# A change to a kernel

A Trainium2 kernel in raw Bass. Each change is traced through the code before it is run; then its result is given, and at the end why.

## The inputs

From the reference program:

~~~python
D_MODEL = 1024
BATCH = 1
SEQ = 512
DEPTH = 1
DEC_BATCH = 8
DEC_SEQ = 4
PAST_LEN = 4096
PAGE_SIZE = 128
N_HEADS_M = 4
HEAD_DIM_M = 256
D_MLSTM = N_HEADS_M * HEAD_DIM_M
MLSTM_CHUNK = 64
POOL_WINDOWS = (2, 4, 8, 16)
N_POOL_GROUPS = 4
POOL_GROUP_DIM = 128
D_POOL = N_POOL_GROUPS * POOL_GROUP_DIM
POOL_BUF = 15
N_EXPERTS = 16
N_EXPERT_GROUPS = 4
EXPERTS_PER_GROUP = N_EXPERTS // N_EXPERT_GROUPS
TOP_K = 2
D_EXPERT = 512
N_IN = 4 * D_MLSTM + 2 * N_HEADS_M + D_POOL + 2 * D_MODEL
ALPHA = (2 * DEPTH) ** 0.25
BETA = (8 * DEPTH) ** -0.25
LN_EPS = 1e-5
kernel_name = "xlstm_pool_moe_hybrid_step"
_drawn_inputs = setup_inputs
def setup_inputs(seed: int = 0) -> dict:
    key = jax.random.key(seed)
    ks = jax.random.split(key, 24)
    nrm = jax.random.normal
    H, dh = N_HEADS_M, HEAD_DIM_M
    forget_bias = jnp.linspace(3.0, 6.0, H)[None, :] + 0.1 * nrm(ks[7], (DEPTH, H))
    input_bias = 0.1 * nrm(ks[8], (DEPTH, H))
    return {
        "x_prompt": nrm(ks[0], (BATCH, SEQ, D_MODEL), jnp.float32),
        "x_sample": nrm(ks[1], (DEC_BATCH, DEC_SEQ, D_MODEL), jnp.float32),
        "state_C": nrm(ks[2], (DEPTH, DEC_BATCH, H, dh, dh), jnp.float32) * dh ** -0.5,
        "state_n": 0.5 * nrm(ks[3], (DEPTH, DEC_BATCH, H, dh), jnp.float32),
        "state_m": 0.5 * nrm(ks[4], (DEPTH, DEC_BATCH, H), jnp.float32),
        "state_pool": nrm(ks[5], (DEPTH, DEC_BATCH, POOL_BUF, D_POOL), jnp.float32),
        "w_in": nrm(ks[6], (DEPTH, D_MODEL, N_IN), jnp.float32) * D_MODEL ** -0.5,
        "b_gate": jnp.concatenate([input_bias, forget_bias], axis=-1).astype(jnp.float32),
        "hn_gain": 1.0 + 0.02 * nrm(ks[9], (DEPTH, H, dh), jnp.float32),
        "w_pool": nrm(ks[10], (DEPTH, N_POOL_GROUPS, POOL_GROUP_DIM, POOL_GROUP_DIM), jnp.float32) * POOL_GROUP_DIM ** -0.5,
        "pool_scale": 1.0 + 0.1 * nrm(ks[11], (DEPTH, D_POOL), jnp.float32),
        "w_proj_a": nrm(ks[12], (DEPTH, D_MLSTM, D_MODEL), jnp.float32) * D_MLSTM ** -0.5,
        "w_proj_b": nrm(ks[13], (DEPTH, D_POOL, D_MODEL), jnp.float32) * D_POOL ** -0.5,
        "w_out": nrm(ks[14], (DEPTH, D_MODEL, D_MODEL), jnp.float32) * (BETA * D_MODEL ** -0.5),
        "ln1_g": 1.0 + 0.02 * nrm(ks[15], (DEPTH, D_MODEL), jnp.float32),
        "ln1_b": 0.02 * nrm(ks[16], (DEPTH, D_MODEL), jnp.float32),
        "ln2_g": 1.0 + 0.02 * nrm(ks[17], (DEPTH, D_MODEL), jnp.float32),
        "ln2_b": 0.02 * nrm(ks[18], (DEPTH, D_MODEL), jnp.float32),
        "w_router": nrm(ks[19], (D_MODEL, N_EXPERTS), jnp.float32) * D_MODEL ** -0.5,
        "b_router": 0.01 * nrm(ks[20], (N_EXPERTS,), jnp.float32),
        "w_e_gate": nrm(ks[21], (DEPTH, N_EXPERTS, D_MODEL, D_EXPERT), jnp.float32) * D_MODEL ** -0.5,
        "w_e_up": nrm(ks[22], (DEPTH, N_EXPERTS, D_MODEL, D_EXPERT), jnp.float32) * D_MODEL ** -0.5,
        "w_e_down": nrm(ks[23], (DEPTH, N_EXPERTS, D_EXPERT, D_MODEL), jnp.float32) * (BETA * D_EXPERT ** -0.5),
    }
def setup_inputs(seed=0):
    import zlib
    import numpy as np
    out = dict(_drawn_inputs(seed))
    spreads = {}
    factors = {}
    for name, (base, spread) in spreads.items():
        noise = np.random.default_rng([zlib.crc32(name.encode()), seed]).standard_normal(out[name].shape)
        drawn = base * np.exp(spread * noise) if base else spread * noise
        out[name] = __import__('jax').numpy.asarray(drawn.astype(out[name].dtype))
    for name, factor in factors.items():
        out[name] = (out[name] * factor).astype(out[name].dtype)
    return out
~~~

## The kernel

This version passes the check below. Parts that the changes do not touch are left out, as marked.

~~~python
from contextlib import ExitStack
import concourse.bass as bass
from concourse import mybir
ALU = mybir.AluOpType
ACT = mybir.ActivationFunctionType
F32 = mybir.dt.float32
F32R = mybir.dt.float32r
BF16 = mybir.dt.bfloat16
I32 = mybir.dt.int32
U32 = mybir.dt.uint32
AX = mybir.AxisListType
P = 128
DM = 1024
SEQ, DB, DT = 512, 8, 4
NS = DB * DT
N = SEQ + NS
PT = SEQ // P
NT = PT + 1
HALF = N // 2
H, DH = 4, 256
NG, GD, BUF = 4, 128, 15
NE, EG, DE = 16, 4, 512
KT = DM // P
VW = DH + 2
ALPHA = 2.0 ** 0.25
# ... lines 26 to 29 left out
ROWS = [P] * PT + [NS]
# ... lines 31 to 43 left out
def _wide_order():
# ... lines 45 to 59 left out
    order += [("XT", NT - 1)]
    return {unit: i for i, unit in enumerate(order)}
Z = _wide_order()
J_WO = Z["WO", 0]
T_COL, T_SIL, T_N, T_HEAD, T_POOL, T_PREV, T_POUT, T_NOUT, T_LOGIT, T_POS = (
# ... lines 65 to 71 stand in the diff
        self.sem, self.base, self.count, self.per, self.turn = sem, 0, 0, 0, 0
    def value(self):
        return self.turn * self.per + (self.base + self.count) if self.per else self.base + self.count
    def mark(self, ins):
        ins.then_inc(self.sem, 1)
# ... lines 77 to 80 left out
    def end(self, turns):
        assert self.count == self.per, (self.count, self.per)
        self.base, self.count, self.per, self.turn = self.base + self.per * turns, 0, 0, 0
def build(nc, consts, x_prompt, x_sample, state_C, state_n, state_m, state_pool, w_in, b_gate, hn_gain, w_pool,
          pool_scale, w_proj_a, w_proj_b, w_out, ln1_g, ln1_b, ln2_g, ln2_b, w_router, b_router, w_e_gate, w_e_up,
          w_e_down, y_prompt, y_sample, C_prompt, n_prompt, m_prompt, pool_prompt, C_sample, n_sample, m_sample,
          pool_sample):
    ctx = ExitStack()
    sems = {}
    def sem(name):
# ... lines 91 to 96 stand in the diff
    cursor = [at0]
    WIDTH = {F32: 4, F32R: 4, BF16: 2, I32: 4, U32: 4}
    def place(name, shape, dt, offset):
        return nc.alloc_sbuf_tensor_at(name, shape, dt, offset=offset)
# ... lines 101 to 105 left out
    def keep(name, shape, dt=F32):
        t = place(name, shape, dt, cursor[0])
        cursor[0] += size(shape, dt)
        return t
# ... lines 110 to 113 left out
    def lay(start, end, *items):
        out = []
        for name, shape, dt in items:
            out.append(place(name, shape, dt, start))
            start += size(shape, dt)
        assert start <= end, (items[-1][0], start - end)
        return out
# ... lines 121 to 130 left out
    seq4 = keep("seq4", [P, 2])
    rep4 = keep("rep4", [H, 3, P])
    wm = keep("wm", [P, H, 2])
    gain = keep("gain", [P, KT])
    pscale = keep("pscale", [P, NG])
# ... lines 136 to 143 stand in the diff
    den = keep("den", [P, 2, NT])
    hst = keep("hst", [P, NT, 6])
    hmv = keep("hmv", [P, NT, 2])
    hve = keep("hve", [P, NT])
    hrs = keep("hrs", [P, NT])
# ... lines 149 to 159 left out
    XW = KT * N + 96
    r_xt = region(2 * XW * 4)
    r_ht = region(KT * N * 4)
    r1 = region(73088)
    end = cursor[0]
    assert end <= limit, (end - limit)
    r_moe = r1 + 31744
    XT_END, HT_END = r_xt + 2 * XW * 4, r1
    x_hi, x_lo = lay(r_xt, XT_END, ("x_hi", [P, XW], F32R), ("x_lo", [P, XW], F32R))
    (ht,) = lay(r_ht, HT_END, ("ht", [P, KT, N], F32))
    (xn,) = lay(r1, end, ("xn", [P, NT, DM], F32))
    li, lf, bcum, g_r, m_r, mt, nm, em = lay(r_ht, HT_END, *[(f"row_{n}", [H, N], F32) for n in
                                             ("li", "lf", "b", "g", "m", "mt", "nm", "em")])
    w_r = lf
# ... lines 174 to 182 stand in the diff
    r_sg = r1 + 13568 + size([P, NT, VW])
    sg0, sg1, sg2, sg3, wp, spn = lay(
        r_sg, r_moe, ("sg0", [P, N], F32), ("sg1", [P, N], F32), ("sg2", [P, N], F32), ("sg3", [P, N], F32),
        ("wp", [P, NG, GD], F32), ("spn", [DB * BUF, NG * GD], F32))
    sga, sgb = lay(r_moe, end, ("sga", [P, N], F32), ("sgb", [P, N], F32))
# ... lines 188 to 201 left out
    x1, lng, lnb = lay(r_xt, XT_END, ("x1", [P, NT, DM], F32), ("lng", [P, DM], F32), ("lnb", [P, DM], F32))
# ... lines 203 to 211 left out
    rsm, rk, before_b, ones_b, gates_ab, dest_f, dx, cnt_v, ovf, incl, obase, zero16, idx_f, ovx, tok_bf, dest_i, idx_i, idx_c, ctl = lay(
# ... lines 213 to 218 left out
    xg0, xg1, xgh0, xgh1, xgl0, xgl1, gs, hs, ys0, ys1, oh2 = lay(
        r_moe, end, ("xg0", [P, DM], F32), ("xg1", [P, DM], F32), ("xgh0", [P, KT, P], F32R),
        ("xgh1", [P, KT, P], F32R), ("xgl0", [P, KT, P], F32R), ("xgl1", [P, KT, P], F32R), ("gs", [P, DE], F32),
        ("hs", [P, DE], F32), ("ys0", [P, DM], F32), ("ys1", [P, DM], F32), ("oh2", [P, 2, NT, P], BF16))
    lg, pr, tmp_r, sel, gate, pos = lay(
# ... lines 224 to 229 stand in the diff
    def expert_slot(n):
        s = n % EXPERT_SLOTS
        return (split_hi[:, s, :], split_lo[:, s, :]) if s < SPLIT_SLOTS else (last_hi[:], last_lo[:])
    ya_rows = place("ya_rows", [P, PT, DM], F32, at_hi)
# ... lines 234 to 237 left out
    psum = ctx.enter_context(nc.psum_tensor("psum", [P, 8, 512], F32))
# ... lines 239 to 244 left out
    def narrow(j):
        return psum[:, 4 + j % 2, :]
    def halves(j):
        return wide(j)[:, :, 0:HALF]
    id_in, cst_in, par_in, gate_in, wg_in, nn_in, spn_in, wp_in, x1in, ln_in, wr_in = (
        sem(n) for n in (
            "id_in", "cst_in", "par_in", "gate_in", "wg_in", "nn_in", "spn_in", "wp_in", "x1in", "ln_in", "wr_in"))
# ... lines 252 to 257 stand in the diff
    z_done, t_done, h_done = sem("z_done"), sem("t_done"), sem("h_done")
    z_free = [sem("z_free0"), sem("z_free1")]
    t_free = [sem("t_free0"), sem("t_free1")]
    h_free = [sem(f"h_free{i}") for i in range(4)]
    x_done, x_lo_ok = sem("x_done"), sem("x_lo_ok")
    x_hi_ok, wgh_ok, wgl_ok, wgz_ok = (sem(n) for n in ("x_hi_ok", "wgh_ok", "wgl_ok", "wgz_ok"))
    dve, act, pool = sem("dve_step"), sem("act_step"), sem("pool_step")
# ... lines 265 to 273 stand in the diff
                         "gl_ok", ))
    mt2_ok, mix_ok, mxh_ok, mxl_ok = (
        sem(n) for n in ("mt2_ok", "mix_ok", "mxh_ok", "mxl_ok"))
    lv_ok, lr_ok, x1_out, x1_ok = (sem(n) for n in ("lv_ok", "lr_ok", "x1_out", "x1_ok"))
    sh_ok, se_ok, sel_ok, slot_ok, oh_ok, ix_done, idx_ok, xa_ok, bf_ok = (
        sem(n) for n in ("sh_ok", "se_ok", "sel_ok", "slot_ok", "oh_ok", "ix_done", "idx_ok", "xa_ok", "bf_ok"))
    xt_done, xgh_ok, xgl_ok, w_used, sig_ok, hs_ok, hi_done, hth_ok, htl_ok, ya_ok, yd_ok, y_out = (
        sem(n) for n in ("xt_done", "xgh_ok", "xgl_ok", "w_used", "sig_ok", "hs_ok", "hi_done", "hth_ok",
                         "htl_ok", "ya_ok", "yd_ok", "y_out"))
    g_in = [sem("g_in0"), sem("g_in1")]
    ys_out = [sem("ys_out0"), sem("ys_out1")]
    oh2_ok, ix2_done, ix2_ok, held_ok = (sem(n) for n in ("oh2_ok", "ix2_done", "ix2_ok", "held_ok"))
    y15_out, last_out = sem("y15_out"), sem("last_out")
    ya_in = [sem(f"ya_in{i}") for i in range(NT)]
    yb_in = [sem(f"yb_in{i}") for i in range(NT)]
    xal_ok, dve_tail = sem("xal_ok"), sem("dve_tail")
    dg_ok, xa2_ok, pc_ok, pf_ok = (sem(n) for n in ("dg_ok", "xa2_ok", "pc_ok", "pf_ok"))
    v2_ok, r2_ok, n2_ok, bias_out = (sem(n) for n in ("v2_ok", "r2_ok", "n2_ok", "bias_out"))
# ... lines 292 to 294 left out
    def z_evacuated(eng, j):
        eng.wait_ge(z_free[j % 2], j // 2 + 1)
    def t_room(eng, j):
        if j >= 2:
            eng.wait_ge(t_free[j % 2], j // 2)
# ... lines 300 to 311 stand in the diff
    def h_evac(eng, h, n):
        eng.wait_ge(state_free(n), states_before(h, n) + 1)
# ... lines 314 to 330 left out
    def dense_split_hi(eng, c):
        eng.wait_ge(raw_in[c % RAW_SLOTS], 16 * (c // RAW_SLOTS + 1))
        if c >= SPLIT_SLOTS:
            eng.wait_ge(z_done, chunk_end(c - SPLIT_SLOTS) + 1)
        nc.scalar.copy(split_hi[:, c % SPLIT_SLOTS, :], raw[:, c % RAW_SLOTS, :]).then_inc(w_hi, 1)
# ... lines 336 to 356 left out
    whole = lambda c: slice(c * P, (c + 1) * P)
# ... lines 358 to 360 left out
    def _(sp):
        def load_chunk(c, src, k=KT):
# ... lines 363 to 365 left out
            dst = raw[:, s, :].rearrange("p (k n) -> p k n", k=k)
            sp.dma_start(dst, src).then_inc(raw_in[s], 16)
        def win(col_, n=256):
            return w_in[0][:, col_:col_ + n].rearrange("(k p) n -> p k n", p=P)
        def load_state(h):
# ... lines 371 to 379 stand in the diff
                sp.dma_start(C_sample[0][:, h, dt * P:(dt + 1) * P, :].rearrange("b p e -> p b e"),
                             cb[:, :, dt, 0:DH]).then_inc(c_out, 16)
# ... lines 382 to 393 left out
        def dense_chunk(c):
            if c < C_O:
                src = win((c % 3) * DM + (c // 3) * DH)
            elif c < C_U:
                src = win(3 * DM + 256 * (c - C_O))
            elif c < C_O3:
                src = win(u0 + 256 * (c - C_U))
            else:
                src = (win(3 * DM + 768), win(g0), win(g0 + DM))[c - C_O3]
# ... lines 403 to 405 left out
        for h in range(H):
            dense_chunk(3 * h + 8)
            if h == 0:
                with nc.allow_non_contiguous_dma(reason="one number for each head and sequence"):
# ... lines 410 to 416 stand in the diff
                store_sample_state(h)
# ... lines 418 to 424 left out
        sp.wait_ge(t_done, T_HEAD + 4 * T_PER_HEAD - 1)
# ... lines 426 to 429 left out
        w_a = w_proj_a[0].rearrange("(k p) n -> p k n", p=P)
# ... lines 431 to 439 stand in the diff
        load_chunk(C_PB + 1, w_b[:, :, 512:1024], k=4)
# ... lines 441 to 449 left out
        sp.wait_ge(z_done, J_WO)
        sp.wait_ge(y_out, 32)
        sp.wait_ge(y15_out, 16)
        for i in range(PT):
            sp.dma_start(x1[:, i, :], x_prompt[0, i * P:(i + 1) * P, :]).then_inc(x1in, 16)
        sp.dma_start(x1[0:NS, PT, :], x_sample.rearrange("b t d -> (b t) d")).then_inc(x1in, 16)
        sp.dma_start(lng[:], ln1_g[0].partition_broadcast(P)).then_inc(ln_in, 16)
        sp.dma_start(lnb[:], ln1_b[0].partition_broadcast(P)).then_inc(ln_in, 16)
        def expert_chunk(slot, n_wait, wt, e, half):
            if n_wait is not None:
                sp.wait_ge(w_lo, n_wait)
            if wt is w_e_down:
                dst = raw2[:, slot, :].rearrange("p (k n) -> p k n", k=2)
                src = wt[0][bass.ds(e, 1)].rearrange("o (p k) n -> p (o k) n", p=P)[:, 2 * half:2 * half + 2, :]
            else:
                dst = raw2[:, slot, :].rearrange("p (k n) -> p k n", k=4)
                src = wt[0][bass.ds(e, 1)].rearrange("o (p k) n -> p (o k) n", p=P)[:, 4 * half:4 * half + 4, :]
            sp.dma_start(dst, src).then_inc(raw2_in[slot], 16)
# ... lines 468 to 471 left out
        for n in range(2):
# ... lines 473 to 484 stand in the diff
                                            (w_e_gate, 0), (w_e_gate, 1))):
# ... lines 486 to 507 left out
        sp.wait_ge(n_out, 64)
# ... lines 509 to 512 left out
    def _(pl):
# ... lines 514 to 516 left out
        with nc.allow_non_contiguous_dma(reason="eight gate columns and small parameters"):
# ... lines 518 to 528 left out
        for b in range(0, XTRA, 4):
            pl.dma_start(y_slots[(NE + b) * P:(NE + b + 4) * P, :].rearrange("(b p) d -> p b d", p=P),
                         x_hi[:, 0:4 * DM].bitcast(F32).rearrange("p (b d) -> p b d", b=4)).then_inc(y_out, 16)
        pl.dma_start(y_slots[(NE - 1) * P:NE * P, :], x_hi[:, 0:DM].bitcast(F32)).then_inc(y15_out, 16)
        for h in range(H):
            pl.wait_ge(var_ok, h + 1)
            nc.gpsimd.tensor_tensor(hrs[:], hve[:], minus_half, ALU.pow).then_inc(rstd_ok, 1)
# ... lines 536 to 554 left out
            pl.dma_start(y_slots[e * P:(e + 1) * P, :], ys[e % 2][:]).then_inc(ys_out[e % 2], 16)
# ... lines 556 to 561 stand in the diff
        pl.wait_ge(y_out, 32)
# ... lines 563 to 600 left out
        for i in range(NT):
# ... lines 602 to 606 left out
            dst = y_prompt[0, i * P:(i + 1) * P, :] if i < PT else y_sample.rearrange("b t d -> (b t) d")
            pl.dma_start(dst, x1[0:r, i, :], accum_op=ALU.add).then_inc(outs, 16)
    @block.scalar
    def _(ac):
# ... lines 611 to 613 left out
        for i in range(NT):
            r = ROWS[i]
            ac.wait_ge(x_done, i + 1)
            src = startup(i).rearrange("p b (q t) -> p (b q) t", q=4)[:, :, 0:r]
# ... lines 618 to 660 left out
        for q, row in enumerate((g_r, em, w_r)):
# ... lines 662 to 669 left out
        for h in range(H):
            j = Z["B", h]
            ac.wait_ge(z_done, j + 1)
            nc.scalar.copy(two(bm[:, h, :]), halves(j)).then_inc(z_free[j % 2], 1)
        dense_split_hi(ac, 5)
        def decay(h):
            ac.wait_ge(diag_ok, h + 1)
# ... lines 677 to 683 left out
            nc.scalar.activation(ps_[:], ps_[:], ACT.Exp).then_inc(e_ok, 1)
        def heads_out(h):
            for c in range(2):
                j = Z["S", h, c]
                ac.wait_ge(z_done, j + 1)
                dst, scale = ht[:, 2 * h + c, :], ch[h % 2][:, 15 + c:16 + c]
                nc.scalar.activation(dst[:, 0:SEQ], wide(j)[:, 0, :], ACT.Copy, scale=scale)
# ... lines 691 to 702 stand in the diff
            if ct >= 2:
                ac.wait_ge(gl_ok, ct - 1)
            nc.scalar.activation(two(s[:]), halves(j), ACT.Sigmoid).then_inc(z_free[j % 2], 1)
        def gate_high(ct):
            ac.wait_ge(hg_ok, ct + 1)
            nc.scalar.copy(gh[:, ct, :], o_gate[ct][:]).then_inc(gh_ok, 1)
        for h in range(H - 1):
            decay(h)
            ac.wait_ge(t_done, T_HEAD + T_PER_HEAD * h + 7)
            ac.wait_ge(qm_ok, h + 1)
# ... lines 713 to 719 stand in the diff
            sample_values(h + 1)
# ... lines 721 to 726 left out
        ac.wait_ge(t_done, T_HEAD + T_PER_HEAD * h + 7)
        ac.wait_ge(qm_ok, h + 1)
        gate_sig(1)
# ... lines 730 to 736 stand in the diff
        gate_high(3)
# ... lines 738 to 743 stand in the diff
        ac.wait_ge(gl_ok, 6)
        for g in range(NG):
            j = Z["U", g]
            ac.wait_ge(z_done, j + 1)
# ... lines 748 to 761 left out
        def mix_sig(t, q):
            j = Z["M", t, q]
            ac.wait_ge(z_done, j + 1)
# ... lines 765 to 806 left out
        def expert_hi(n, used_sem, used, in_more=0, slot=None):
# ... lines 808 to 810 left out
            nc.scalar.copy(hi, raw2[:, n % MOE_SLOTS, :]).then_inc(w_hi, 1)
        def evac_x1t(i):
            r, j = ROWS[i], Z["XT", i]
            ac.wait_ge(z_done, j + 1)
            src = wide(j).rearrange("p b (q t) -> p (b q) t", q=4)[:, :, 0:r]
            nc.scalar.copy(x1t[i % 2][:, :, 0:r], src).then_inc(z_free[j % 2], 1)
# ... lines 817 to 824 left out
        expert_hi(2, z_done, Z["T", NT - 1] + 1)
# ... lines 826 to 834 stand in the diff
            nc.scalar.copy(hth[:], psum[:, 6, :].rearrange("p (q t) -> p q t", q=4)).then_inc(hth_ok, 1)
        def gate_sigmoid():
            nc.scalar.activation(gs[:], psum[:, 2, :], ACT.Sigmoid).then_inc(sig_ok, 1)
        def store_half(e):
# ... lines 839 to 844 stand in the diff
        ac.wait_ge(xt_done, 2)
# ... lines 846 to 851 left out
        def turn(e, odd, last=False, y_used=None):
# ... lines 853 to 863 left out
                    expert_hi(n0 - 2 + j, w_used, 6 * e + (j - 1), more)
# ... lines 865 to 870 stand in the diff
        turn(1, True)
        turn(2, False)
        with ac.Fori(1, NE // 2 - 1) as t:
            turn(2 * t + 1, True, y_used=(ys_out[0], 16 * t))
# ... lines 875 to 905 left out
    def _(ve_):
# ... lines 907 to 917 left out
        for i in range(NT):
            r = ROWS[i]
            ve_.wait_ge(x_hi_ok, i + 1)
            dst = lambda t: t[:, 0:KT * N].rearrange("p (k t) -> p k t", k=KT)[:, :, i * P:i * P + r]
            src = startup(i).rearrange("p b (q t) -> p (b q) t", q=4)[:, :, 0:r]
# ... lines 923 to 969 left out
        ve_.wait_ge(t_done, T_COL + 1)
        cols = narrow(T_COL)[:, 0:3 * NT * H].rearrange("p (q i h) -> p q i h", q=3, i=NT)
        v.tensor_copy(col[:], cols).then_inc(t_free[T_COL % 2], 1)
        ve_.wait_ge(t_done, T_SIL + 1)
        v.tensor_copy(sb40[:].rearrange("p h n -> p (h n)"), narrow(T_SIL)[:, 0:H * (NS + DB)]
                      ).then_inc(t_free[T_SIL % 2], 1)
        ve_.wait_ge(t_done, T_N + 1)
        v.tensor_copy(ntr[:].rearrange("p c b h -> p (c b h)"), narrow(T_N)[:, 0:2 * NS]).then_inc(t_free[T_N % 2], 1)
# ... lines 978 to 990 left out
        dense_split_lo(ve_, 4)
# ... lines 992 to 997 stand in the diff
        def gate_mult(ct):
            z_evacuated(ve_, Z["O", ct])
            z_evacuated(ve_, Z["S", ct // 2, ct % 2])
# ... lines 1001 to 1005 left out
        def decay_start(h):
# ... lines 1007 to 1013 left out
            for i in range(PT):
                v.scalar_tensor_tensor(pb[:, PB_AT[i]:PB_AT[i] + P], bm[:, h, i * P:i * P + P], c[:, i:i + 1],
                                       const("causal"), ALU.add, ALU.add)
            v.scalar_tensor_tensor(ps_[:], bm[0:NS, h, SEQ:N], c[0:NS, PT:PT + 1], const("causal_s", NS),
                                   ALU.add, ALU.add).then_inc(diag_ok, 1)
# ... lines 1019 to 1024 stand in the diff
                                       None, ALU.mult)
            last.then_inc(t_free[j % 2], 1)
        def sample_queries(h):
            if h:
                ve_.wait_ge(c_upd, h)
            v.tensor_copy(cb[:, :, :, DH:DH + 1].rearrange("p b c o -> p b (c o)"),
                          ntr[:, :, :, h].rearrange("p c b -> p b c")).then_inc(n_ok, 1)
# ... lines 1032 to 1035 left out
            last.then_inc(qm_ok, 1)
        def sample_keys(h):
            j = T_HEAD + T_PER_HEAD * h + 2
            ve_.wait_ge(t_done, j + 1)
            v.tensor_tensor(kwm[:], bc(narrow(j)[:, 0:DH], 1, [P, 2, DH]), bc(wm[:, h, :], 2, [P, 2, DH]), ALU.mult)
            ve_.wait_ge(e_ok, h + 1)
            v.tensor_tensor(ps_[:], narrow(j)[0:NS, DH:DH + NS], ps_[:], ALU.mult).then_inc(t_free[j % 2], 1)
        def scores(h, i):
            j = T_HEAD + T_PER_HEAD * h + 3 + i
            w = SEQ - i * P
            ve_.wait_ge(t_done, j + 1)
            d = pb[:, PB_AT[i]:PB_AT[i] + w]
            v.tensor_tensor(d, narrow(j)[:, 0:w], d, ALU.mult).then_inc(t_free[j % 2], 1)
        def normalised(h, i):
            j, r = T_HEAD + T_PER_HEAD * h + 7 + i, P
            ve_.wait_ge(t_done, j + 1)
# ... lines 1052 to 1055 left out
            v.tensor_scalar(hh[0:r, i, :], narrow(j)[0:r, 0:DH], den[0:r, 1, i:i + 1], None, ALU.mult
                            ).then_inc(t_free[j % 2], 1)
# ... lines 1058 to 1066 stand in the diff
            v.tensor_scalar(hve[:], hmv[:, :, 1:2].rearrange("p i o -> p (i o)"), EPS, None, ALU.add
# ... lines 1068 to 1074 stand in the diff
        def norm(h):
            ve_.wait_ge(rstd_ok, h + 1)
            for i in range(NT):
                last = v.tensor_scalar(hh[:, i, :], hh[:, i, :], hmv[:, i, 0:1], hrs[:, i:i + 1], ALU.subtract, ALU.mult)
# ... lines 1079 to 1085 stand in the diff
            decay_start(h)
            if h == 0:
                dense_split_lo(ve_, 5)
            keys(h, 0)
# ... lines 1090 to 1114 left out
            if last_head:
                gate_mult(3)
# ... lines 1117 to 1130 stand in the diff
                gate_mult(5)
                gate_low(4)
# ... lines 1133 to 1137 left out
        ve_.wait_ge(t_done, T_POOL + 1)
# ... lines 1139 to 1142 left out
        last.then_inc(t_free[T_POOL % 2], 1)
        t_evacuated(ve_, T_POOL)
        z_evacuated(ve_, Z["U", 2])
        z_evacuated(ve_, Z["U", 3])
        v.tensor_copy(po[:, :, 0:BUF], ext[:, :, SEQ:SEQ + BUF])
        for g in range(NG):
# ... lines 1149 to 1155 stand in the diff
        v.tensor_copy(pool_p[:], narrow(T_PREV)[0:BUF, :]).then_inc(t_free[T_PREV % 2], 1)
        ve_.wait_ge(t_done, T_POUT + 1)
        v.tensor_copy(pool_s[:], narrow(T_POUT)[0:DB * BUF, :]).then_inc(t_free[T_POUT % 2], 1)
        step(v.tensor_tensor(sbb[:, :, 3:EXT], sa[:, 1:4, 3:EXT], sa[:, 1:4, 1:EXT - 2], ALU.add))
# ... lines 1160 to 1166 stand in the diff
        gate_low(7)
        dense_split_lo(ve_, C_GA0 + 1)
# ... lines 1169 to 1219 left out
        v.tensor_copy(before_b[:], const("before"))
# ... lines 1221 to 1291 left out
        ve_.wait_ge(t_done, T_POS + 1)
# ... lines 1293 to 1295 left out
        def slots_of(g):
# ... lines 1297 to 1299 left out
                                       bc(tmp_r[:, i, e0:e1], 2, [P, e1 - e0, P]), ALU.is_equal)
# ... lines 1301 to 1306 stand in the diff
            step(v.tensor_copy(idx_f[:, 2 * e0:2 * e1], psum[:, 7, 2 * e0:2 * e1]))
            pair = idx_f[:, 2 * e0:2 * e1].rearrange("p (e q) -> p e q", q=2)
            v.scalar_tensor_tensor(idx_i[:, e0:e1].unsqueeze(2), pair[:, :, 1:2], float(P), pair[:, :, 0:1], ALU.mult,
# ... lines 1310 to 1316 stand in the diff
        step(v.reciprocal(rsm[:, 4, 0:NT], rsm[:, 0, 0:NT]))
# ... lines 1318 to 1382 left out
        def turn(e, odd, last=False, y_used=None):
# ... lines 1384 to 1394 left out
                    silu(e)
# ... lines 1396 to 1401 stand in the diff
        turn(1, True)
# ... lines 1403 to 1405 left out
        turn(3, True, y_used=(ys_out[0], 16))
        rows_of(3)
        slots_of(4)
        turn(4, False, y_used=(ys_out[1], 16))
        turn(5, True, y_used=(ys_out[0], 32))
        rows_of(4)
        slots_of(5)
        turn(6, False, y_used=(ys_out[1], 32))
        choice_gates()
        turn(7, True, y_used=(ys_out[0], 48))
        rows_of(5)
        turn(8, False, y_used=(ys_out[1], 48))
# ... lines 1418 to 1487 left out
    def _(pe):
        mm = nc.tensor.matmul
        ident = const("ident")
# ... lines 1491 to 1549 left out
        for q, row in enumerate((g_r, em, w_r)):
            for i in range(NT):
                at = (q * NT + i) * H
                src = row[:, i * P:i * P + P] if i < PT else rep4[:, q, :]
# ... lines 1554 to 1573 left out
        def heads_in(h):
            pe.wait_ge(hn_ok, h + 1)
            for c in range(2):
# ... lines 1577 to 1581 left out
                last.then_inc(z_done, 1)
        def keys_in(h, q):
# ... lines 1584 to 1595 left out
            last.then_inc(t_done, 1)
        def scores_in(h, i):
            j = T_HEAD + T_PER_HEAD * h + 3 + i
            t_room(pe, j)
            for c in range(2):
# ... lines 1601 to 1614 stand in the diff
            t_evacuated(pe, T_HEAD + T_PER_HEAD * h + 3 + t)
            for i in range(t + 1):
                at = PB_AT[i] + (t - i) * P
                last = mm(narrow(j)[:, 0:VW], pb[:, at:at + P], ve[:, i, :], start=i == 0, stop=i == t)
            last.then_inc(t_done, 1)
        def sample_rows_out(h):
# ... lines 1621 to 1623 left out
            pe.wait_ge(n_ok, h + 1)
            pe.wait_ge(qm_ok, h + 1)
# ... lines 1626 to 1633 left out
            last.then_inc(t_done, 1)
        def sample_state_in(h, u):
            b, c = u // 2, u % 2
            if u == 0:
# ... lines 1638 to 1644 stand in the diff
                   ).then_inc(h_done, 1)
# ... lines 1646 to 1651 left out
        for h in range(H):
# ... lines 1653 to 1665 left out
            scores_in(h, 1)
# ... lines 1667 to 1673 stand in the diff
            beside(h, 2, 1)
# ... lines 1675 to 1696 left out
        last.then_inc(t_done, 1)
        project(*gate_unit(6), x_hi, x_lo)
        pe.wait_ge(po_ok, 1)
        for j, a, n in ((T_PREV, 0, BUF), (T_POUT, BUF, rows)):
            t_room(pe, j)
            for g in range(NG):
                last = nc.tensor.transpose(narrow(j)[0:n, whole(g)], po[:, g, a:a + n], ident)
# ... lines 1704 to 1710 stand in the diff
        def pooled(g):
# ... lines 1712 to 1716 left out
            last.then_inc(z_done, 1)
# ... lines 1718 to 1769 left out
        def x1_columns(i):
# ... lines 1771 to 1776 left out
            last.then_inc(z_done, 1)
# ... lines 1778 to 1794 left out
            x1_columns(i - 1)
# ... lines 1796 to 1801 stand in the diff
        out = narrow(T_POS)
        chosen = selb[:].rearrange("p i e -> p (i e)")
        mm(out[:, 0:NE], before_b[:], chosen[:, 0:NE], start=True, stop=True)
        for k in range(1, NT + 1):
            mm(out[:, k * NE:(NT + 1) * NE], ones_b[:], chosen[:, 0:(NT + 1 - k) * NE], start=k == 1, stop=False)
        mm(out[:, NE:NT * NE], before_b[:], chosen[:, NE:NT * NE], start=False, stop=True).then_inc(t_done, 1)
        def rows_of(g):
            pe.wait_ge(oh_ok, g + 1)
            for e in range(OH_FIRST[g], OH_FIRST[g + 1]):
                for i in range(NT):
# ... lines 1812 to 1819 stand in the diff
            for k in range(KT):
                last = nc.tensor.transpose(out[:, k, :], cols[:, k, :], ident)
# ... lines 1822 to 1849 left out
        def hidden_in():
            cols = hs[:].rearrange("t (p k) -> t k p", k=4)
            for k in range(4):
# ... lines 1853 to 1858 stand in the diff
            pe.wait_ge(w_lo, C_MOE + n + 1)
# ... lines 1860 to 1868 left out
        def turn(e, odd, n0, next_rows, first=False):
# ... lines 1870 to 1999 left out
~~~

## The check

Each version is built for the chip and then run in the instruction-level simulator with its race detector on. The run must end, and the outputs must be finite and agree with the reference within bounds. A version can fail by a data race, a semaphore race, a deadlock, NaN or inf, wrong values, a read of memory that it has not written, or a refusal by the build. The simulator fills memory that was never written with NaN and refuses most reads of bytes that still belong to an earlier tile.

## Change 1, to the kernel above

~~~diff
--- before.py
+++ after.py
@@ -65,7 +65,9 @@
     0, 1, 2, 3, 51, 52, 53, 54, 55, 56)
 T_PER_HEAD = 12
 OH_FIRST = (0, 1, 4, 7, 10, 13, NE)
-H_PER_HEAD = 18
+H_PER_HEAD = 16
+KVW = PT * (DH + VW)
+PS_BANK = (6, 0, 1, 2, 3, 5, 6, 4)
 S_ROWS = NS // 4
 class Steps:
     def __init__(self, sem):
@@ -91,6 +93,7 @@
         sems[name] = ctx.enter_context(nc.semaphore(name))
         return sems[name]
     x1_rows = nc.dram_tensor("x1_rows", [N, DM], F32).ap()
+    kv_rows = nc.dram_tensor("kv_rows", [H, P, KVW], F32).ap()
     y_slots = nc.dram_tensor("y_slots", [(NE + XTRA) * P, DM], F32).ap()
     at0 = (nc.sbuf_base + 63) // 64 * 64
     limit = nc.sbuf_usable_end
@@ -136,8 +139,8 @@
     nn = keep("nn", [NS, DH])
     ntr = keep("ntr", [P, 2, DB, H])
     ch = [keep("ch0", [P, 32]), keep("ch1", [P, 32])]
-    ncols = keep("ncols", [P, 72])
-    nrows = keep("nrows", [72, P])
+    ncols = keep("ncols", [P, 64])
+    nrows = keep("nrows", [64, P])
     held = keep("held", [1, 1])
     warm = keep("warm", [1, 1])
     rsx = keep("rsx", [P, 1])
@@ -174,9 +177,8 @@
     qt, kt, kw = lay(r1, r1 + 13568, ("qt", [P, 2, N], F32), ("kt", [P, 2, SEQ + P], F32), ("kw", [P, PT, DH], F32))
     ve, kwm, pb, ps_ = lay(r1 + 13568, r_moe, ("ve", [P, NT, VW], F32), ("kwm", [P, 2, DH], F32),
                            ("pb", [P, 1280], F32), ("ps_", [NS, NS], F32))
-    bm, smk, qm, cp, cb, hh = lay(r_moe, end, ("bm", [P, H, N], F32), ("smk", [P, H, DB, NS], F32),
-                                  ("qm", [P, 2, DB, NS], F32), ("cp", [P, 2, VW], F32),
-                                  ("cb", [P, DB, 2, VW], F32), ("hh", [P, NT, DH], F32))
+    bm, smk, qm, cb, hh = lay(r_moe, end, ("bm", [P, H, N], F32), ("smk", [P, H, DB, NS], F32),
+                                  ("qm", [P, 2, DB, NS], F32), ("cb", [P, DB, 2, VW], F32), ("hh", [P, NT, DH], F32))
     wg_hi, wg_lo = lay(r1 + NT * DM * 4, end, ("wg_hi", [P, KT, P], F32R), ("wg_lo", [P, KT, P], F32R))
     gh = place("gh", [P, KT, N], F32R, r1)
     (gl,) = lay(r_ht, HT_END, ("gl", [P, KT, N], F32R))
@@ -224,6 +226,9 @@
         r_moe + 9 * DM * 4 + 2 * NT * P * 2, end,
         *[(n, [P, NT, NE], F32) for n in ("lg", "pr", "tmp_r", "sel", "gate", "pos")])
     dest = lg
+    *kv, cpa = lay(r_moe, r_moe + 9 * DM * 4 + 2 * NT * P * 2, *[(f"kv{h}", [P, KVW], F32) for h in range(H)],
+                   ("cpa", [P, 6, VW], F32))
+    cpb = place("cpb", [P, 2, VW], F32, r_xt + NT * DM * 4 + DM * 4)
     xg, xgh, xgl, ys = (xg0, xg1), (xgh0, xgh1), (xgl0, xgl1), (ys0, ys1)
     last_hi = place("last_hi", [P, CHUNK], F32R, at_raw)
     last_lo = place("last_lo", [P, CHUNK], F32R, at_raw + CHUNK * 4)
@@ -252,6 +257,8 @@
     x_in = [sem(f"x_in{i}") for i in range(NT)]
     raw_in = [sem(f"raw_in{i}") for i in range(RAW_SLOTS)]
     raw2_in = [sem(f"raw2_in{i}") for i in range(MOE_SLOTS)]
+    kv_out, ps_done, ps_ok = (sem(n) for n in ("kv_out", "ps_done", "ps_ok"))
+    kv_in = [sem(f"kv_in{h}") for h in range(H)]
     c_in, c_out, cp_out, outs, m_out, n_out, pool_out = (
         sem(n) for n in ("c_in", "c_out", "cp_out", "outs", "m_out", "n_out", "pool_out"))
     w_hi, w_lo = sem("w_hi"), sem("w_lo")
@@ -265,9 +272,8 @@
     gate_m, gate_l, row_ok, em_ok, rows_dve = (
         sem(n) for n in ("gate_m", "gate_l", "row_ok", "em_ok", "rows_dve"))
     ready = sem("ready")
-    diag_ok, e_ok, n_ok, qm_ok, var_ok, rstd_ok, hn_ok, c_upd, cp_ok, = (
-        sem(n) for n in ("diag_ok", "e_ok", "n_ok", "qm_ok", "var_ok", "rstd_ok", "hn_ok", "c_upd", "cp_ok",
-                         ))
+    diag_ok, e_ok, n_ok, qm_ok, var_ok, rstd_ok, hn_ok, c_upd = (
+        sem(n) for n in ("diag_ok", "e_ok", "n_ok", "qm_ok", "var_ok", "rstd_ok", "hn_ok", "c_upd"))
     sv_ok = sem("sv_ok")
     pt_ok, po_ok, pbh_ok, hg_ok, gh_ok, gl_ok, = (
         sem(n) for n in ("pt_ok", "po_ok", "pbh_ok", "hg_ok", "gh_ok",
@@ -300,12 +306,13 @@
     def t_evacuated(eng, j):
         eng.wait_ge(t_free[j % 2], j // 2 + 1)
     def state_bank(n):
-        return (6, 7, 4, 5)[n if n < 2 else (n - 2) % 4]
+        return (6, 7, 4, 5)[n % 4]
     def states_before(h, n):
-        q = n if n < 2 else (n - 2) % 4
-        return (5 * h + (0 if n < 2 else 1 + (n - 2) // 4)) if q < 2 else 4 * h + (n - 2) // 4
+        return 4 * h + n // 4
     def state_free(n):
-        return h_free[n if n < 2 else (n - 2) % 4]
+        return h_free[n % 4]
+    def prompt_state(g):
+        return psum[:, PS_BANK[g], 128:128 + VW], cpa[:, g, :] if g < 6 else cpb[:, g - 6, :]
     def h_room(eng, h, n):
         if states_before(h, n):
             eng.wait_ge(state_free(n), states_before(h, n))
@@ -371,9 +378,26 @@
             for dt in range(2):
                 src = state_C[0][:, h, dt * P:(dt + 1) * P, :].rearrange("b p e -> p b e")
                 sp.dma_start(cb[:, :, dt, 0:DH], src).then_inc(c_in, 16)
-        def store_prompt_state(h):
-            sp.wait_ge(cp_ok, h + 1)
-            sp.dma_start(C_prompt[0, 0, h].rearrange("(t p) e -> p t e", p=P), cp[:, :, 0:DH]).then_inc(cp_out, 16)
+        def store_keys_values(h):
+            t_evacuated(sp, T_HEAD + T_PER_HEAD * h)
+            t_evacuated(sp, T_HEAD + T_PER_HEAD * h + 1)
+            sp.dma_start(kv_rows[h, :, 0:PT * DH], kw[:].rearrange("p i d -> p (i d)")).then_inc(kv_out, 16)
+            z_evacuated(sp, Z["V", h])
+            sp.dma_start(kv_rows[h, :, PT * DH:KVW], ve[:, 0:PT, :].rearrange("p i e -> p (i e)")).then_inc(kv_out, 16)
+        def load_keys_values():
+            sp.wait_ge(z_done, Z["T", NT - 1] + 1)
+            sp.wait_ge(kv_out, 32 * H)
+            for h in range(H):
+                sp.dma_start(kv[h][:], kv_rows[h]).then_inc(kv_in[h], 16)
+        def store_prompt_states():
+            for h in range(H):
+                sp.wait_ge(ps_ok, 2 * h + 2)
+                src = cpa[:, 2 * h:2 * h + 2, :] if h < 3 else cpb[:]
+                sp.dma_start(C_prompt[0, 0, h].rearrange("(t p) e -> p t e", p=P), src[:, :, 0:DH]).then_inc(cp_out, 16)
+            with nc.allow_non_contiguous_dma(reason="one number for each row of a state"):
+                dst = n_prompt[0, 0].rearrange("h (t p) -> p (h t)", p=P)
+                sp.dma_start(dst[:, 0:6].unsqueeze(2), cpa[:, :, DH:DH + 1]).then_inc(n_out, 16)
+                sp.dma_start(dst[:, 6:8].unsqueeze(2), cpb[:, :, DH:DH + 1]).then_inc(n_out, 16)
         def store_sample_state(h):
             sp.wait_ge(c_upd, h + 1)
             for dt in range(2):
@@ -410,7 +434,7 @@
                     sp.wait_ge(rows_dve, 1)
                     sp.dma_start(m_prompt[0].rearrange("o h -> h o"), mout[:, DB:DB + 1]).then_inc(m_out, 16)
                     sp.dma_start(m_sample[0].rearrange("b h -> h b"), mout[:, 0:DB]).then_inc(m_out, 16)
-            store_prompt_state(h)
+            store_keys_values(h)
             dense_chunk(3 * h + 9)
             dense_chunk(3 * h + 10)
             if h < H - 1:
@@ -431,9 +455,8 @@
         load_chunk(C_PB, w_b[:, :, 0:512], k=4)
         t_evacuated(sp, T_NOUT)
         for dt in range(2):
-            sp.dma_start(n_prompt[0, 0][:, dt * P:(dt + 1) * P], nrows[4 * dt:4 * dt + 4, :]).then_inc(n_out, 16)
             sp.dma_start(n_sample[0][:, :, dt * P:(dt + 1) * P].rearrange("b h d -> (b h) d"),
-                         nrows[8 + 32 * dt:40 + 32 * dt, :]).then_inc(n_out, 16)
+                         nrows[32 * dt:32 + 32 * dt, :]).then_inc(n_out, 16)
         t_evacuated(sp, T_POUT)
         sp.dma_start(pool_prompt[0, 0], pool_p[:]).then_inc(pool_out, 16)
         sp.dma_start(pool_sample[0].rearrange("b j c -> (b j) c"), pool_s[:]).then_inc(pool_out, 16)
@@ -473,12 +496,15 @@
             expert_chunk(4 + n, None, w_e_gate, 1, n)
         def store_rows():
             for i in range(NT):
+                if i == 3:
+                    load_keys_values()
                 sp.wait_ge(x1_ok, i + 1)
                 r = ROWS[i]
                 sp.dma_start(x1_rows[i * P:i * P + r, :], x1[0:r, i, :]).then_inc(x1_out, 16)
         store_rows()
         sp.wait_ge(x1_out, 16 * NT)
         sp.dma_start(lng[:], ln2_g[0].partition_broadcast(P)).then_inc(ln_in, 16)
+        store_prompt_states()
         sp.wait_ge(g_in[0], 16)
         with sp.Fori(1, NE - 1) as e:
             for j, (wt, half) in enumerate(((w_e_up, 0), (w_e_up, 1), (w_e_down, 0), (w_e_down, 1),
@@ -556,6 +582,7 @@
         pl.wait_ge(y15_out, 16)
         pl.wait_ge(idx_ok, 1)
         pl.wait_ge(x1_out, 16 * NT)
+        pl.wait_ge(ps_done, 2)
         gather(0)
         pl.wait_ge(idx_ok, 2)
         gather(1)
@@ -691,12 +718,6 @@
                 mine = wide(j)[:, 1, 0:4 * (NS + S_ROWS)].rearrange("p (g n) -> p g n", g=4)[:, :, 0:S_ROWS]
                 nc.scalar.activation(dst[:, SEQ:N].rearrange("p (g n) -> p g n", g=4), mine, ACT.Copy, scale=scale
                                      ).then_inc(z_free[j % 2], 1)
-        def prompt_state(h):
-            if h:
-                ac.wait_ge(cp_out, 16 * h)
-            for dt in range(2):
-                ac.wait_ge(h_done, H_PER_HEAD * h + dt + 1)
-                nc.scalar.copy(cp[:, dt, :], psum[:, state_bank(dt), 0:VW]).then_inc(state_free(dt), 1)
         def gate_sig(ct):
             j, s = Z["O", ct], o_gate[ct]
             ac.wait_ge(z_done, j + 1)
@@ -713,7 +734,6 @@
             query(h + 1, 0)
             query(h + 1, 1)
             dense_split_hi(ac, 3 * h + 6)
-            prompt_state(h)
             key(h + 1, 0)
             key(h + 1, 1)
             dense_split_hi(ac, 3 * h + 7)
@@ -730,7 +750,6 @@
         gate_high(0)
         gate_high(1)
         dense_split_hi(ac, C_U)
-        prompt_state(h)
         gate_sig(2)
         gate_high(2)
         gate_sig(3)
@@ -738,6 +757,7 @@
         dense_split_hi(ac, C_U + 1)
         gate_sig(4)
         gate_sig(5)
+        ac.wait_ge(kv_out, 32 * H)
         gate_high(4)
         gate_high(5)
         dense_split_hi(ac, C_O3)
@@ -826,9 +846,10 @@
         expert_hi(3, z_done, Z["T", NT - 1] + 1)
         nc.scalar.activation(warm[:], const("ones", 1)[:, 0:1], ACT.Sigmoid)
         ac.wait_ge(x1_out, 16 * NT)
-        for i in range(NT):
-            r = ROWS[i]
-            nc.scalar.mul(x1[0:r, i, :], x1[0:r, i, :], ALPHA).then_inc(xal_ok, 1)
+        for g in range(2 * H):
+            src, dst = prompt_state(g)
+            ac.wait_ge(ps_done, g + 1)
+            nc.scalar.copy(dst, src).then_inc(ps_ok, 1)
         def split_x(e):
             nc.scalar.copy(xgh[e % 2][:], wide(0).rearrange("p b (q t) -> p (b q) t", q=4)).then_inc(xgh_ok, 1)
         def split_h():
@@ -839,6 +860,9 @@
             nc.scalar.copy(ys[e % 2][:, 0:512], psum[:, 4, :]).then_inc(ya_ok, 1)
         ac.wait_ge(xt_done, 1)
         split_x(0)
+        for i in range(NT):
+            r = ROWS[i]
+            nc.scalar.mul(x1[0:r, i, :], x1[0:r, i, :], ALPHA).then_inc(xal_ok, 1)
         expert_hi(4, w_used, 1)
         ac.wait_ge(w_used, 2)
         gate_sigmoid()
@@ -865,6 +889,9 @@
             ac.wait_ge(w_used, 6 * e + 4)
             if y_used is not None:
                 ac.wait_ge(*y_used)
+            if y_used is None:
+                ac.wait_ge(cp_out, 16 * H)
+                ac.wait_ge(n_out, 64)
             store_half(0 if odd else 1)
             ac.wait_ge(hi_done, e + 1)
             split_h()
@@ -992,6 +1019,8 @@
         def values(h):
             j = Z["V", h]
             ve_.wait_ge(z_done, j + 1)
+            if h:
+                ve_.wait_ge(kv_out, 32 * h)
             v.tensor_copy(ve[:, 0:PT, 0:DH], wide(j).rearrange("p b (q n) -> p (b q) n", q=2)
                           ).then_inc(z_free[j % 2], 1)
         values(0)
@@ -1019,6 +1048,8 @@
         def keys(h, q):
             j = T_HEAD + T_PER_HEAD * h + q
             ve_.wait_ge(t_done, j + 1)
+            if h:
+                ve_.wait_ge(kv_out, 32 * h)
             for k in range(2):
                 i = 2 * q + k
                 last = v.tensor_scalar(kw[:, i, :], narrow(j)[:, k * DH:(k + 1) * DH], ch[h % 2][:, 10 + i:11 + i],
@@ -1058,9 +1089,6 @@
             t_evacuated(ve_, j)
             step(v.bn_stats(hst[0:r, i, :], hh[0:r, i, :]))
         def variance(h):
-            h_evac(ve_, h, 1)
-            v.tensor_copy(ncols[:, 0:8].rearrange("p (c h) -> p c h", c=2)[:, :, h:h + 1], cp[:, :, DH:DH + 1]
-                          ).then_inc(cp_ok, 1)
             for i in range(NT):
                 last = v.bn_aggr(hmv[:, i, :], hst[:, i, :])
             step(last)
@@ -1068,7 +1096,7 @@
                             ).then_inc(var_ok, 1)
         def states(h, first, end_):
             for n in range(first, end_):
-                b, c = 2 * ((n - 2) % 4) + (n - 2) // 8, (n - 2) // 4 % 2
+                b, c = 2 * (n % 4) + n // 8, n // 4 % 2
                 ve_.wait_ge(h_done, H_PER_HEAD * h + n + 1)
                 v.scalar_tensor_tensor(cb[:, b, c, :], cb[:, b, c, :], ch[h % 2][:, 17 + b:18 + b],
                                        psum[:, state_bank(n), 0:VW], ALU.mult, ALU.add).then_inc(state_free(n), 1)
@@ -1079,7 +1107,7 @@
             last.then_inc(hn_ok, 1)
         def states_end(h):
             h_evac(ve_, h, H_PER_HEAD - 1)
-            v.tensor_copy(ncols[:, 8:72].rearrange("p (c b h) -> p b c h", c=2, b=DB)[:, :, :, h:h + 1],
+            v.tensor_copy(ncols[:, 0:64].rearrange("p (c b h) -> p b c h", c=2, b=DB)[:, :, :, h:h + 1],
                           cb[:, :, :, DH:DH + 1]).then_inc(c_upd, 1)
         for h in range(H):
             last_head = h == H - 1
@@ -1117,14 +1145,14 @@
                 gate_low(3)
             normalised(h, 4)
             variance(h)
-            states(h, 2, 6)
+            states(h, 0, 4)
             norm(h)
-            states(h, 6, 10)
+            states(h, 4, 8)
             dense_split_lo(ve_, C_U + 1 if last_head else 3 * h + 7)
-            states(h, 10, 14)
+            states(h, 8, 12)
             if not last_head:
                 values(h + 1)
-            states(h, 14, H_PER_HEAD)
+            states(h, 12, H_PER_HEAD)
             states_end(h)
             if last_head:
                 gate_mult(4)
@@ -1149,7 +1177,6 @@
             last = v.tensor_copy(po[:, g, BUF:].rearrange("p (b t) -> p b t", b=DB), seqs(ext, g)[:, :, DT:DT + BUF])
         last.then_inc(po_ok, 1)
         ve_.wait_ge(c_out, 32 * H)
-        ve_.wait_ge(cp_out, 16 * H)
         ve_.wait_ge(z_done, Z["S", H - 1, 1] + 1)
         step(v.tensor_tensor(sa[:, :, 1:EXT], ext[:, :, 1:EXT], ext[:, :, 0:EXT - 1], ALU.add))
         ve_.wait_ge(t_done, T_PREV + 1)
@@ -1160,7 +1187,7 @@
         step(v.tensor_tensor(sa[:, 2:4, 7:EXT], sbb[:, 1:3, 7:EXT], sbb[:, 1:3, 3:EXT - 4], ALU.add))
         step(v.tensor_tensor(sbb[:, 2, 15:EXT], sa[:, 3, 15:EXT], sa[:, 3, 7:EXT - 8], ALU.add))
         ve_.wait_ge(t_done, T_NOUT + 1)
-        v.tensor_copy(nrows[:], narrow(T_NOUT)[0:72, 0:P]).then_inc(t_free[T_NOUT % 2], 1)
+        v.tensor_copy(nrows[:], narrow(T_NOUT)[0:64, 0:P]).then_inc(t_free[T_NOUT % 2], 1)
         gate_mult(6)
         gate_mult(7)
         gate_low(6)
@@ -1301,6 +1328,7 @@
             last.then_inc(oh_ok, 1)
         slots_of(0)
         v.tensor_copy(pos[:], places)
+        v.tensor_copy(cnt_v[:], narrow(T_POS)[:, NT * NE:(NT + 1) * NE]).then_inc(t_free[T_POS % 2], 1)
         def rows_of(g):
             e0, e1 = OH_FIRST[g], OH_FIRST[g + 1]
             ve_.wait_ge(ix_done, g + 1)
@@ -1310,7 +1338,6 @@
                                    ALU.add).then_inc(idx_ok, 1)
         rows_of(0)
         slots_of(1)
-        v.tensor_copy(cnt_v[:], narrow(T_POS)[:, NT * NE:(NT + 1) * NE])
         step(v.tensor_tensor(gate[:], pr[:], sel[:], ALU.mult))
         step(v.tensor_reduce(rsm[:, 0, 0:NT], gate[:], AX.X, ALU.add))
         step(v.tensor_scalar(rsm[:, 0, 0:NT], rsm[:, 0, 0:NT], 1e-37, None, ALU.max))
@@ -1396,6 +1423,9 @@
             ve_.wait_ge(w_used, 6 * e + 4)
             if y_used is not None:
                 ve_.wait_ge(*y_used)
+            if y_used is None:
+                ve_.wait_ge(cp_out, 16 * H)
+                ve_.wait_ge(n_out, 64)
             store_half(0 if odd else 1)
             ve_.wait_ge(hth_ok, e + 1)
             h_low()
@@ -1601,14 +1631,6 @@
                 last = mm(narrow(j)[:, 0:SEQ - i * P], kt[:, c, i * P:i * P + P], qt[:, c, i * P:SEQ], start=c == 0,
                           stop=c == 1)
             last.then_inc(t_done, 1)
-        def prompt_state_in(h):
-            z_evacuated(pe, Z["V", h])
-            t_evacuated(pe, T_HEAD + T_PER_HEAD * h + 1)
-            for c in range(2):
-                h_room(pe, h, c)
-                for i in range(PT):
-                    last = mm(psum[:, state_bank(c), 0:VW], kw[:, i, whole(c)], ve[:, i, :], start=i == 0, stop=i == PT - 1)
-                last.then_inc(h_done, 1)
         def rows_out(h, t):
             j = T_HEAD + T_PER_HEAD * h + 7 + t
             t_room(pe, j)
@@ -1638,7 +1660,7 @@
                 t_evacuated(pe, T_HEAD + T_PER_HEAD * h + 10)
                 t_evacuated(pe, T_HEAD + T_PER_HEAD * h + 11)
             for g in range(4):
-                n = 2 + 4 * u + g
+                n = 4 * u + g
                 h_room(pe, h, n)
                 rows = slice(g * NS, (g + 1) * NS)
                 mm(psum[:, state_bank(n), 0:VW], kwm[rows, b, whole(c)], ve[rows, PT, :], start=True, stop=True
@@ -1667,7 +1689,6 @@
             scores_in(h, 2)
             beside(h, 1, 1)
             scores_in(h, 3)
-            prompt_state_in(h)
             rows_out(h, 0)
             beside(h, 2, 0)
             rows_out(h, 1)
@@ -1704,7 +1725,7 @@
             last.then_inc(t_done, 1)
         t_room(pe, T_NOUT)
         pe.wait_ge(c_upd, H)
-        nc.tensor.transpose(narrow(T_NOUT)[0:72, 0:P], ncols[:], ident).then_inc(t_done, 1)
+        nc.tensor.transpose(narrow(T_NOUT)[0:64, 0:P], ncols[:], ident).then_inc(t_done, 1)
         project(*gate_unit(7), x_hi, x_lo)
         def gate_of_mix(q):
             project(Z["M", 0, q], C_GA0 + q // 2, (q % 2) * P, x_hi, x_lo)
@@ -1796,6 +1817,26 @@
         logits_in(NT - 2)
         x1_columns(NT - 1)
         logits_in(NT - 1).then_inc(t_done, 1)
+        def prompt_states(first, end_):
+            for n in range(first, end_):
+                g, i = divmod(n, PT)
+                h, c = divmod(g, 2)
+                if n % (2 * PT) == 0:
+                    pe.wait_ge(kv_in[h], 16)
+                if n == 5 * PT:
+                    t_evacuated(pe, T_LOGIT)
+                if n == 6 * PT:
+                    pe.wait_ge(ps_ok, 1)
+                if n == 7 * PT:
+                    t_evacuated(pe, T_POS)
+                keys = kv[h][:, i * DH + c * P:i * DH + c * P + P]
+                values = kv[h][:, PT * DH + i * VW:PT * DH + (i + 1) * VW]
+                last = mm(prompt_state(g)[0], keys, values, start=i == 0, stop=i == PT - 1)
+                if i == PT - 1:
+                    last.then_inc(ps_done, 1)
+        z_evacuated(pe, Z["XT", NT - 2])
+        z_evacuated(pe, Z["XT", NT - 1])
+        prompt_states(0, 12)
         pe.wait_ge(bf_ok, 1)
         pe.wait_ge(sel_ok, 1)
         t_room(pe, T_POS)
@@ -1812,8 +1853,11 @@
                     last = mm(psum[:, 7, 2 * e:2 * e + 2], onehot[:, i, e - OH_FIRST[g], :], tok_bf[:, 2 * i:2 * i + 2],
                               start=i == 0, stop=i == NT - 1)
             last.then_inc(ix_done, 1)
+        prompt_states(12, 16)
         rows_of(0)
+        prompt_states(16, 23)
         rows_of(1)
+        prompt_states(23, 4 * 2 * H)
         def rows_in(e):
             out = wide(0).rearrange("p b (q t) -> p (b q) t", q=4)
             cols = xg[e % 2][:].rearrange("t (p k) -> t k p", k=KT)
@@ -1853,6 +1897,7 @@
                 last = nc.tensor.transpose(psum[:, 6, k * P:(k + 1) * P], cols[:, k, :], ident)
             last.then_inc(hi_done, 1)
         pe.wait_ge(g_in[0], 16)
+        pe.wait_ge(ps_ok, 3)
         rows_in(0)
         pe.wait_ge(xgh_ok, 1)
         for n in range(4):
~~~

### Trace

Step 1. Inventory, in diff order.
- Constants: `H_PER_HEAD` 18→16, `KVW`=4·(256+258)=2056, `PS_BANK`. DRAM `kv_rows`.
- `ncols`/`nrows` 72→64. `cp` leaves the lay, so `cb` and `hh` move down 2080 bytes.
- `kv0..3` and `cpa` from r_moe; `cpb` on the bytes of `lnb`. Semaphores `kv_out`, `ps_done`, `ps_ok`, `kv_in[4]`; `cp_ok` goes.
- `state_bank`, `states_before`, `state_free` renumbered; `prompt_state(g)` added.
- SP: stores kw/ve per head, reloads before x1 row 3, stores prompt states after `x1_out`; n stores changed.
- Pool: `ps_done` 2 before `gather(0)`.
- ACT: per-head copies gone, `kv_out` before `gate_high(4)`, eight copies, `ALPHA` scaling moved, waits in `turn`.
- DVE: `kv_out` waits in `values`/`keys`, `variance` shortened, states from 0, `cp_out` wait gone, `cnt_v` copy moved with an increment, waits in `turn`.
- PE: `prompt_state_in` gone, `prompt_states` in four pieces, `ps_ok` 3 before `rows_in(0)`.

Step 2. Is the sample state renumbering consistent? PE uses `n = 4 * u + g`, b=u//2, c=u%2. DVE uses b=2·(n%4)+n//8, c=n//4%2. For n=0: sequence 0, c=0, bank 6. For n=7: g=3, u=1, sequence 6, c=1, bank 5. For n=15: g=3, u=3, sequence 7, c=1. Each bank has four states a head, so `4 * h + n // 4` counts its evacuations: h=1, n=0 waits for 4, and `h_evac(h,15)` waits `h_free[3]` ≥ 4h+4. Both agree. The waits that guard banks 4 and 5 for the next head's keys are in lines left out.

Step 3. What went with `prompt_state_in`? Its waits on `Z["V", h]` and the key evacuation also preceded `rows_out`. `rows_out` waits `t_evacuated(... + 3 + t)`, incremented by DVE `scores`, after `values(h)` in DVE's FIFO. `ve` is still ordered for PE, and PE no longer reads `kw`.

Step 4. Are kw and ve stored before being overwritten? SP waits for both key evacuations and for `Z["V", h]`; two DMAs bring `kv_out` to 32(h+1). `values(h+1)` and `keys(h+1, q)` wait for exactly that. Could a younger DMA fill the count? Head h+1's stores need `keys(h+1)` evacuated, which itself waited for the full count. After head 3, `gh` lies on r1: qt 4352, kt 5120, so kw spans 9472..13568. `gate_high(3)` ends at 8704; `gate_high(4)` starts there and comes after `ac.wait_ge(kv_out, 32 * H)`. The line closes kw, and ve too. The writer of ve's ones columns is left out.

Step 5. Does DVE waiting on SP close a cycle? SP's store in head h follows `dense_chunk(3h+8)`, whose raw slot needs a split no later than 3h+7 even with one slot. DVE runs `dense_split_lo(3h+7)` before `values(h+1)`. No cycle there.

Step 6. Space. Each kv is 8224 bytes, four are 32896, cpa 6192, sum 39088. The bound is 36864+2560=39424, leaving 336; rounding each size to 64 gives 33024+6208=39232, still inside. cpb takes 2064 of lnb's 4096. The lay containing `cb` shrank.

Step 7. Does moving `cb` expose it? It now starts on cp's old bytes at 14848 from r_moe. Reusers of those bytes needed the `cp_out` wait; the printed one before `sa` keeps `c_out` at 32·H, which covers cb. Other overlays are left out. `hh` starts at 31360, beyond cb's end.

Step 8. The reload. SP waits for `z_done` of T's last unit and `kv_out` 128 before writing kv. Does that unit depend on SP's later row stores? DVE evacuates it, and `x1_ok` is not made by SP. What else occupies r_moe at that time is in left-out placement lines. `lg`..`pos` lie above the kv region.

Step 9. PSUM in `prompt_states`. Columns 128..385 fit 512.
- g=0 in bank 6 follows `c_upd` H.
- g=1..4 use banks 0..3, after `z_evacuated` for the last two XT units.
- g=5, n=20, bank 5, waits for `t_free[1]` ≥ 28. The logits' evacuation is left out, so its increment cannot be checked.
- g=6, n=24, bank 6 again, waits `ps_ok` 1.
- g=7, n=28, bank 4, waits `t_free[0]` ≥ 29; the moved `cnt_v` copy supplies the increment, after `pos` is copied from `places`.
The piece boundary at 23 splits g=5 after i=2; `rows_of(1)` writes bank 7 only, so as the Trainium skill's page "PSUM — Partial Sum Buffer" states, its start flag clears bits only in that bank and g=5 keeps its sum.

Step 10. Is there a cycle over `rows_of`? DVE makes `oh_ok` 1, copies pos and cnt_v, then waits `ix_done` 1. PE runs g=3 and `rows_of(0)`, which needs only `oh_ok` 1. Then g=4 and part of g=5, then `rows_of(1)` with `oh_ok` 2. ACT needs `x1_out`, produced by SP without PE's prompt work. PE's `ps_ok` 1 therefore comes.

Step 11. Reuse of kv and the banks by the experts. In floats, xg0 and xg1 cover 0..2047, inside kv0 (0..2055); `ps_done` 2 says both of its groups finished. xgh and xgl follow `xt_done`, after all PE prompt work, since the TensorE page of the Trainium skill has matmuls complete in program order. `rows_in(0)` writes banks 0 and 1 after `ps_ok` 3, covering g=1 and 2. Banks 2..6 are written after `xgh_ok` 1, which ACT gives after all eight copies. ys1 (8192..9215) meets cpa (8224..9771): both ACT and DVE wait `cp_out` 64 and `n_out` 64 in turns without `y_used`. oh2's first writer is left out.

Step 12. Is cpb safe on `lnb`? ACT writes it after `x1_out` 80, when every normalised row has been computed and stored. No printed reload of lnb follows before the stores; a later one is not shown.

Step 13. Values. Group g=2h+c uses key columns i·256+c·128 and value rows at 1024+i·258, matching the two stores. `C_prompt` takes groups 2h, 2h+1. `n_prompt` as `p (h t)` has column 2h+t, with 0..5 from cpa and 6..7 from cpb. `n_out` totals 2+2 DMAs, 64, the final wait. `ncols` 64 transposes to 64 rows; c=0 gives 0..31, c=1 gives 32..63.

Step 14. The scaling move. `x1` is still multiplied after `x1_out`; `xal_ok` comes later, after `split_x(0)`, which depends on `xt_done` 1. The `xal_ok` waiter is not printed, but index making, as printed, does not use it.

Step 15. No printed line shows a fault. The riskiest new access is g=5 in bank 5, resting on `t_evacuated(pe, T_LOGIT)`, whose increment is unseen; a missing one would hang. The next is cpa under ys1, closed by `ac.wait_ge(cp_out, 16 * H)`, `ac.wait_ge(n_out, 64)` and their DVE twins. The forecast is a pass, with a hang as the main alternative.

Verdict before the run: it passes the check (chance of passing: 80 in 100).

### Result

The version passed the check. It also gave the right result on a Trainium2 chip.

## Why change 1 passed

A near version failed with a data race:

~~~text
PsumBankConflict: PSUM bank conflict (core 0): DVE READ(psum) and the earlier PE WRITE(psum) both use PSUM bank 7, partitions 0-31, and nothing orders them: the earlier instruction is PE instruction #4197 and engine DVE is only synchronized with PE instructions through #4188.
Prior Instruction I-7821 :  PE Matmult out=[dt.float32@psum_set+3712:[[4096, 128], [1, 258]]] in=[dt.float32@kv3_183_set+1798:[[2056, 128], [1, 258]], dt.float32@kv3_183_set+896:[[2056, 128], [1, 128]]] start_tensor_calc=False stop_tensor_calc=True tile_size=(128, 128) tile_position=(0, 0)  update:S[ps_done]++1
[cut]
~~~

From that version to this one:

~~~diff
--- before.py
+++ after.py
@@ -68,5 +68,5 @@
 H_PER_HEAD = 16
 KVW = PT * (DH + VW)
-PS_BANK = (6, 0, 1, 2, 3, 5, 6, 7)
+PS_BANK = (6, 0, 1, 2, 3, 5, 6, 4)
 S_ROWS = NS // 4
 class Steps:
@@ -1329,4 +1329,5 @@
         slots_of(0)
         v.tensor_copy(pos[:], places)
+        v.tensor_copy(cnt_v[:], narrow(T_POS)[:, NT * NE:(NT + 1) * NE]).then_inc(t_free[T_POS % 2], 1)
         def rows_of(g):
             e0, e1 = OH_FIRST[g], OH_FIRST[g + 1]
@@ -1338,5 +1339,4 @@
         rows_of(0)
         slots_of(1)
-        v.tensor_copy(cnt_v[:], narrow(T_POS)[:, NT * NE:(NT + 1) * NE])
         step(v.tensor_tensor(gate[:], pr[:], sel[:], ALU.mult))
         step(v.tensor_reduce(rsm[:, 0, 0:NT], gate[:], AX.X, ALU.add))
@@ -1828,4 +1828,6 @@
                 if n == 6 * PT:
                     pe.wait_ge(ps_ok, 1)
+                if n == 7 * PT:
+                    t_evacuated(pe, T_POS)
                 keys = kv[h][:, i * DH + c * P:i * DH + c * P + P]
                 values = kv[h][:, PT * DH + i * VW:PT * DH + (i + 1) * VW]
~~~

The fragile place is the PSUM bank of the last prompt-state group, g=7. In the near version `PS_BANK` ended in 7, the bank that `rows_of(g)` uses. PE issues `rows_of(1)` and then `prompt_states(23, 4 * 2 * H)`. DVE waits only for `ix_done` 2 before it reads `psum[:, 7, 2 * e0:2 * e1]`, so nothing orders that read against g=7.

The message fits. `psum_set+3712` is 7·512+128; `kv3_183_set+1798` is 1024+3·258 and `+896` is 3·256+128, so this is n=31. Nine matmuls, n=23 to 31, follow `rows_of(1)`, and 4197−4188=9; #4188 is likely its last matmul. Disjoint columns do not help: the message and the PSUM page both judge by bank and 32-partition quadrant.

Now `PS_BANK` ends in 4. That is `narrow(T_POS)`'s bank, 4+56%2, whose last printed DVE read is the `cnt_v` copy. This copy now follows `pos` and carries `.then_inc(t_free[T_POS % 2], 1)`. PE runs `t_evacuated(pe, T_POS)`, a wait for 29, at n=28. ACT's copy of g=7 waits for `ps_done` 8, and `xgh_ok` holds back the expert's later writes to bank 4.

The trace in hindsight. The forecast was right. Step 9 decided it: it ties g=7 in bank 4 to `t_free[0]` ≥ 29 and to the increment of the moved `cnt_v` copy. Step 10 shows that DVE reaches that copy without waiting for g=7. Neither names the unordered DVE read of bank 7 that the near version suffered, and step 15 ranks g=5 as riskier.

The pass settles, for this run, the unseen `T_LOGIT` increment (a missing one would hang), the overlays in steps 7 and 8, the waits for banks 4 and 5 in step 2, a later `lnb` reload in step 12 and the `xal_ok` waiter in step 14. All of these rested on left-out lines.

To carry over. When matmul groups are interleaved with work that shares PSUM, list for each group every other engine's read of that bank, even in disjoint columns. Then find, for each such read, a wait on PE before the group's first matmul that the read satisfies, or a wait on the reader for the group's last matmul.
